# A change to a kernel

A Trainium2 kernel in raw Bass. Each change is traced through the code before it is run; then its result is given, and at the end why.

## The inputs

From the reference program:

~~~python
D_MODEL = 1024
BATCH = 1
SEQ = 256
DEPTH = 2
DEC_BATCH = 8
DEC_SEQ = 1
PAST_LEN = 2048
PAGE_SIZE = 128
SSD_HEADS = 16
SSD_HEAD_DIM = 64
SSD_INNER = SSD_HEADS * SSD_HEAD_DIM
SSD_GROUPS = 2
SSD_STATE = 128
SSD_CONV_DIM = SSD_INNER + 2 * SSD_GROUPS * SSD_STATE
CONV_WIDTH = 4
CHUNK = 128
LRU_HEADS = 16
LRU_BLOCK = 64
LRU_WIDTH = LRU_HEADS * LRU_BLOCK
LRU_C = 8.0
MIX_WIDTH = SSD_INNER + LRU_WIDTH
IN_WIDTH = SSD_INNER + SSD_CONV_DIM + SSD_HEADS + 2 * LRU_WIDTH
D_FF = 2816
N_EXPERTS = 8
TOP_K = 2
D_FF_EXPERT = 3584
N_DENSE = (DEPTH + 1) // 2
N_MOE = DEPTH // 2
EPS = 1e-6
kernel_name = "hymba_ssd_rglru_moe_step"
~~~

The reference program's inputs, by name, type and shape:

~~~text
x_prompt: float32 [1, 256, 1024]
x_sample: float32 [8, 1, 1024]
state_ssd: float32 [2, 8, 16, 64, 128]
state_ssd_conv: float32 [2, 8, 3, 1536]
state_lru: float32 [2, 8, 1024]
state_lru_conv: float32 [2, 8, 3, 1024]
ln_mix: float32 [2, 1024]
w_in: float32 [2, 1024, 4624]
ssd_conv_w: float32 [2, 4, 1536]
ssd_conv_b: float32 [2, 1536]
ssd_dt_bias: float32 [2, 16]
ssd_A_log: float32 [2, 16]
ssd_D: float32 [2, 16]
ssd_norm: float32 [2, 1024]
lru_conv_w: float32 [2, 4, 1024]
lru_conv_b: float32 [2, 1024]
lru_w_a: float32 [2, 16, 64, 64]
lru_b_a: float32 [2, 1024]
lru_w_x: float32 [2, 16, 64, 64]
lru_b_x: float32 [2, 1024]
lru_lambda: float32 [2, 1024]
lru_norm: float32 [2, 1024]
w_out: float32 [2, 2048, 1024]
ln_ffn: float32 [2, 1024]
ffn_w_gate: float32 [1, 1024, 2816]
ffn_w_up: float32 [1, 1024, 2816]
ffn_w_down: float32 [1, 2816, 1024]
moe_w_router: float32 [1, 1024, 8]
moe_w_gate: float32 [1, 8, 1024, 3584]
moe_w_up: float32 [1, 8, 1024, 3584]
moe_w_down: float32 [1, 8, 3584, 1024]
ln_final: float32 [1024]
~~~

## The kernel

This version passes the check below. Parts that the changes do not touch are left out, as marked.

~~~python
from contextlib import ExitStack
import concourse.bass as bass
from concourse import mybir
P = 128
F32 = mybir.dt.float32
I32 = mybir.dt.int32
ALU = mybir.AluOpType
ACT = mybir.ActivationFunctionType
AX = mybir.AxisListType
LAYERS = 2
D = 1024
KD = D // P
TP, NB = 256, 8
T = TP + NB
Q = 128
NC = TP // Q
HEADS, HD, GROUPS, NS = 16, 64, 2, 128
CW = 4
XBC = 1536 // P
XT = 1024 // P
IN_W = 4624
COL_Z, COL_XBC, COL_DT, COL_XL, COL_GATE = 0, 1024, 2560, 2576, 3600
FF = 2816
FT = FF // P
NE, FE = 8, 3584
STEPS = FE // 512
EPS = 1e-6
LRU_C = 8.0
BIG = 1e30
TINY = 1e-30
RING = 6
UNIT = 2048
SLOTS = P
SCATTERS = 7
PAR_LOADS = 2 * 17
SP, PE, ACTE, DVE = (mybir.EngineType.SP, mybir.EngineType.PE, mybir.EngineType.Activation, mybir.EngineType.DVE)
PASSES = 3
JOBS = NE * PASSES
PA = dict(ln_mix=0, conv_w=8, conv_b=56, ssd_norm=68, lru_norm=76, ln_ffn=84, b_a=92, b_x=100, lam=108)
PA_ROWS = 116
PB = dict(lconv_w=0, lconv_b=32, h0=40)
PB_ROWS = 104
PCOLS = PA_ROWS + PB_ROWS + 3 * 96 + 2 * 96
class BankPlan:
    def __init__(self):
        self.count = [0] * 8
        self.where = {}
    def add(self, bank, *name):
        assert name not in self.where, name
        self.where[name] = (bank, self.count[bank])
        self.count[bank] += 1
# ... lines 52 to 55 left out
    def tile(*name):
        pl.add((BA, BB)[tiles[0] % 2], *name)
        tiles[0] += 1
# ... lines 59 to 121 left out
PLAN, TILES = plan_fills()
def dense_units():
    units = []
    def proj(kind, w, l, col, m_tiles, k_parts, last):
        for m in range(0, m_tiles, 2):
            for k0, kn in k_parts:
                units.append((w, l, k0, kn, col + m * P, last(m + 1)))
    for l in range(LAYERS):
        whole = [(0, KD)]
        for kind, col, n in (("xbc", COL_XBC, XBC), ("xl", COL_XL, XT), ("z", COL_Z, XT), ("gate", COL_GATE, XT)):
            proj(kind, "w_in", l, col, n, whole, lambda m, kind=kind, l=l: (kind, l, m))
        proj("out", "w_out", l, 0, KD, [(0, 8), (8, 8)], lambda m, l=l: ("out", l, m))
        if l == 0:
            for m in range(0, FT, 2):
                units.append(("ffn_w_gate", 0, 0, KD, m * P, ("fg", m + 1)))
                units.append(("ffn_w_up", 0, 0, KD, m * P, ("fu", m + 1)))
            proj("fd", "ffn_w_down", 0, 0, KD, [(0, 8), (8, 8), (16, 6)], lambda m: ("fd", m))
    return units
UNITS = dense_units()
def unit_of(kind, l, m):
    last = {"fg": ("fg", m | 1), "fu": ("fu", m | 1), "fd": ("fd", m | 1)}.get(kind, (kind, l, m | 1))
    return [i for i, u in enumerate(UNITS) if u[5] == last]
def trunk(nc, a, o):
    with ExitStack() as ctx:
        def sb(name, shape, dt=F32):
            return ctx.enter_context(nc.sbuf_tensor(name, shape, dt))
        def sem(name):
            return ctx.enter_context(nc.semaphore(name))
        bank = [ctx.enter_context(nc.psum_tensor(f"bank{i}", [P, 512], F32)) for i in range(8)]
# ... lines 151 to 155 left out
        before = sb("before", [P, P])
# ... lines 157 to 167 left out
        decay8 = sb("decay8", [P, LAYERS, XT])
        ndecay8 = sb("ndecay8", [P, LAYERS, XT])
        w_dt = sb("w_dt", [P, KD, HEADS])
        gate_w = sb("gate_w", [P, 2, XT, P])
        wring = sb("wring", [P, RING, UNIT])
        xT = sb("xT", [P, KD, T])
        hn = sb("hn", [P, KD, T])
        rs = sb("rs", [P, 3, T])
        arena = sb("arena", [P, 27200])
        at = [0]
        def carve(*shape):
            n = 1
            for s in shape:
                n *= s
            ap = arena[:, at[0]:at[0] + n]
            at[0] += n
            names = "abcd"[:len(shape)]
            if len(shape) == 1:
                return ap
            return ap.rearrange(f"p ({' '.join(names)}) -> p {' '.join(names)}",
                                **{k: s for k, s in zip(names, shape)})
        raw_seg = at[0]
        raw = carve(XBC, T + 3)
        at[0] = raw_seg
# ... lines 192 to 195 left out
        at[0] = xlraw_at
        ig = carve(XT, T)
        at[0] = xlraw_at
        stf = carve(XT, NS)
        at[0] = xlraw_at + XT * (T + 3)
# ... lines 201 to 206 left out
        at[0] = ygl_at
# ... lines 208 to 212 left out
        at[0] = dtxe_at
# ... lines 214 to 216 left out
        at[0] = r_at
        crow = carve(XBC * P)
        at[0] = r_at + XT * T
        th_at = at[0]
        th = carve(XT, T)
        at[0] = th_at
        lrow = carve(XT * P)
        at[0] = th_at + XT * T
        sq = th
        states = carve(2, XT, NS)
        htf = carve(HEADS * HD)
        prod = htf.rearrange("p (m n) -> p m n", n=NS)
        mixer_end = at[0]
        at[0] = 0
        hid = carve(FT, T)
        silu_t = carve(2, T)
        at[0] = 0
        x_in = carve(3, D)
        par_in = carve(14, P)
        at[0] = 0
        hntok = carve(3, D)
        acc = carve(3, D)
        ysb = carve(D)
        xg = carve(2, 4, P)
        act_g = carve(2, 512)
        act_h = carve(2, 512)
        act_t = carve(2, 4, P)
        logit = carve(3, NE)
        cmp_a = carve(3, NE, NE)
        cmp_b = carve(3, NE, NE)
# ... lines 247 to 256 left out
        sct = carve(3, P)
        m1 = carve(3)
        gsum = carve(3)
        outt = carve(3, D)
        gfin = carve(D)
        ssum = carve(3)
        osc = carve(D)
        assert max(mixer_end, at[0]) <= 27200, (mixer_end, at[0])
        passes = sb("passes", [1, 2], I32)
        most = sb("most", [P, 2])
        dts = sb("dts", [HEADS, 6, T])
        DT, DTA, CUM, DEC, WDEC = 4, 5, 0, 1, 2
        sdt = sb("sdt", [HEADS, 2 * NB + 1])
        diag = sb("diag", [HEADS, HEADS])
        tok = sb("tok", [P, 7, HEADS])
        ecum = sb("ecum", [P, HEADS])
        hexp = sb("hexp", [P, XT, 2 * NB + 1])
        sdx = sb("sdx", [P, XT, NB])
        ysam = sb("ysam", [P, XT, NB])
        cs_t = sb("cs_t", [P, 2, XBC, NB])
        lam_t = sb("lam_t", [P, 4, LAYERS, XT])
        full = [sem(f"full{i}") for i in range(8)]
        evac = [sem(f"evac{i}") for i in range(8)]
        consts_ready = sem("consts_ready")
# ... lines 281 to 286 left out
        w_landed = [sem(f"w_landed{i}") for i in range(RING)]
        st_landed = [sem(f"st_landed{i}") for i in range(2)]
        st_stored = [sem(f"st_stored{i}") for i in range(2)]
        dve_step = sem("dve_step")
        act_step = sem("act_step")
# ... lines 292 to 328 left out
        hrows_out = sem("hrows_out")
# ... lines 330 to 337 left out
        selg_ready = sem("selg_ready")
        sct_zero = sem("sct_zero")
        down_done = sem("down_done")
        acc_done = sem("acc_done")
        picks_ready = sem("picks_ready")
        max_ready = sem("max_ready")
        lexp_ready = sem("lexp_ready")
# ... lines 345 to 354 left out
        def par_rows(i):
            return (PA_ROWS, PB_ROWS, 96, 96, 96, 96, 96)[i % 7]
        def st_view(t, l, b):
            return t[l, b].rearrange("(m h) p n -> (h p) m n", h=2)
        def fill(*name):
            return PLAN.where[name]
        w_view = {k: a[k].rearrange("l (k p) n -> l p k n", p=P)
                  for k in ("w_in", "w_out", "ffn_w_gate", "ffn_w_up", "ffn_w_down")}
        eg = a["moe_w_gate"].rearrange("a e (k p) n -> (a e) p k n", p=P)
        eu = a["moe_w_up"].rearrange("a e (k p) n -> (a e) p k n", p=P)
        ed = a["moe_w_down"].rearrange("a e (k p) n -> (a e) p k n", p=P)
        def col(l, table, name, i=0):
            base = 0 if table is PA else PA_ROWS
            c = base + table[name] + i
            return par[:, l, c:c + 1]
        def ssd_state_cols(l, k):
            c0 = PA_ROWS + PB_ROWS
            return par[:, l, c0:c0 + 288].rearrange("p (b k m) -> p k m b", b=NB, k=3)[:, k]
        def lru_state_cols(l, k):
            c0 = PA_ROWS + PB_ROWS + 288
            return par[:, l, c0:c0 + 192].rearrange("p (b k m) -> p k m b", b=NB, k=3)[:, k]
        moe0 = PLAN.count
        G_BANK, U_BANK, T_BANK, S_BANK = BA, BB, BN, Q0
        Y_BANKS, X_BANKS = (Q1, Q2), (Q3, Q4)
        block = ctx.enter_context(nc.Block())
        def slot_of_unit(i):
            return (i - len(UNITS)) % RING
        landed0 = [sum(slot_of_unit(i) == s for i in range(len(UNITS))) for s in range(RING)]
        @block.sync
        def _(sp):
            for i, (w, l, k0, kn, c, last) in enumerate(UNITS):
                if i >= RING:
                    b, n = fill(*UNITS[i - RING][5])
                    sp.wait_ge(full[b], n + 1)
                s = slot_of_unit(i)
                dst = wring[:, s, 0:kn * 256].rearrange("p (k n) -> p k n", k=kn)
                sp.dma_start(dst, w_view[w][l, :, k0:k0 + kn, c:c + 256]).then_inc(w_landed[s], 16)
            def load(slot, view, e, k0, kn, c, cn):
                dst = wring[:, slot, :].rearrange("p (k n) -> p k n", k=kn)
                src = view[bass.ds(e, 1), :, k0:k0 + kn, c:c + cn].rearrange("a p k n -> p (a k) n")
                sp.dma_start(dst, src).then_inc(w_landed[slot], 16)
            def load_gate(e, s):
                for i in range(2):
                    load(i, eg, e, 4 * i, 4, 512 * s, 512)
            def load_up(e, s):
                for i in range(2):
                    load(2 + i, eu, e, 4 * i, 4, 512 * s, 512)
            def load_down(e, s):
                for i in range(2):
                    load(4 + i, ed, e, 4 * s + 2 * i, 2, 0, D)
            def job(e, j, first):
                for s in range(STEPS + 1):
                    if s < STEPS:
                        if first and s == 0:
                            for i in range(2):
                                b, n = fill(*UNITS[len(UNITS) - RING + i][5])
                                sp.wait_ge(full[b], n + 1)
                            load_gate(e, s)
                            for i in range(2):
                                b, n = fill(*UNITS[len(UNITS) - RING + 2 + i][5])
                                sp.wait_ge(full[b], n + 1)
                            load_up(e, s)
                        else:
                            sp.wait_ge(full[G_BANK], moe0[G_BANK] + j * STEPS + s)
                            load_gate(e, s)
                            sp.wait_ge(full[U_BANK], moe0[U_BANK] + j * STEPS + s)
                            load_up(e, s)
                    if s > 0:
                        if first and s == 1:
                            b, n = fill(*UNITS[-1][5])
                            sp.wait_ge(full[b], n + 1)
                        else:
                            sp.wait_ge(down_done, j * STEPS + s - 1)
                        load_down(e, s - 1)
            job(0, 0, True)
            with sp.Fori(1, NE) as e:
                job(e, e, False)
            sp.wait_ge(passes_ready, 1)
            more = nc.values_load(passes[0:1, 0:1], engines=[SP], min_val=NE, max_val=JOBS)
            with nc.If(more > NE):
# ... lines 435 to 437 left out
            with nc.Else():
                sp.wait_ge(passes_ready, 1)
        @block.gpsimd
        def _(pool):
# ... lines 442 to 445 left out
            def rows(view, tile, r0, n):
                nonlocal np_loads
                pool.dma_start(par_in[r0:r0 + n, tile, :], view).then_inc(par_landed, 16)
                np_loads += 1
# ... lines 450 to 494 left out
            def load_states(l, b):
                pool.dma_start(states[:, b % 2, :, :], st_view(a["state_ssd"], l, b)
                               ).then_inc(st_landed[b % 2], 16)
# ... lines 498 to 559 left out
        def _(pe):
            def begin(*name):
                b, n = fill(*name)
                if n:
                    pe.wait_ge(evac[b], n)
                return bank[b]
            def done(ins, *name):
                ins.then_inc(full[fill(*name)[0]], 1)
            def evacuated(*name):
                b, n = fill(*name)
                pe.wait_ge(evac[b], n + 1)
            def mm(out, lhsT, rhs, start=True, stop=True):
                return nc.tensor.matmul(out, lhsT, rhs, start=start, stop=stop)
            def flip(out, in_):
                k = in_.shape[0]
                return nc.tensor.transpose(out, in_, ident[0:k, 0:k])
            def unit_landed(i):
                s = slot_of_unit(i)
                before_it = sum(slot_of_unit(x) == s for x in range(i))
                pe.wait_ge(w_landed[s], 16 * (before_it + 1))
# ... lines 580 to 594 left out
            def mean_square(name, weight, squares, ready):
                out = begin(*name)
                for i, s in enumerate(squares):
                    ready(i)
                    ins = mm(out[:, 0:T], weight, s, start=i == 0, stop=i == len(squares) - 1)
                done(ins, *name)
# ... lines 601 to 618 left out
                def normed(first, base):
                    return (lambda k: pe.wait_ge(hn_ready, base + k + 1)) if first else None
# ... lines 621 to 765 left out
            done(ins, "rank")
            def gather(bank_ready, filled):
                for i in range(2):
                    out = bank_ready(i)
                    for q in range(4):
                        d0 = (4 * i + q) * P
                        for t in range(3):
                            n = P if t < 2 else NB
                            ins = mm(out[:, q * P:(q + 1) * P], hntok[0:n, t, d0:d0 + P], sel_m[0:n, t, :],
                                     start=t == 0, stop=t == 2)
                    filled(ins, i)
            for t in range(3):
                for h in range(2):
                    evacuated("hntok", t, h)
            pe.wait_ge(selm_ready, 1)
            gather(lambda i: begin("gather", i), lambda ins, i: done(ins, "gather", i))
            def weights_landed(slot, loads):
                pe.wait_ge(w_landed[slot], 16 * (landed0[slot] + loads))
            def gate_or_up(b, slot, n):
                pe.wait_ge(evac[b], moe0[b] + n)
                for k in range(KD):
                    if k % 4 == 0:
                        weights_landed(slot + k // 4, n + 1)
                    w = wring[:, slot + k // 4, :].rearrange("p (k n) -> p k n", k=4)
                    ins = mm(bank[b][:, :], xg[:, k // 4, k % 4, :], w[:, k % 4, :],
                             start=k == 0, stop=k == KD - 1)
                ins.then_inc(full[b], 1)
            def transposes(s, n):
                pe.wait_ge(evac[U_BANK], moe0[U_BANK] + n + 1)
                pe.wait_ge(evac[T_BANK], moe0[T_BANK] + n)
                for i in range(4):
                    ins = flip(bank[T_BANK][:, i * P:(i + 1) * P], act_h[:, s % 2, i * P:(i + 1) * P])
                ins.then_inc(full[T_BANK], 1)
            def down(s, n):
                pe.wait_ge(evac[T_BANK], moe0[T_BANK] + n + 1)
                for k in range(4):
                    if k % 2 == 0:
                        weights_landed(4 + k // 2, n + 1)
                    w = wring[:, 4 + k // 2, :].rearrange("p (k n) -> p k n", k=2)
                    for h in range(2):
                        ins = mm(bank[Y_BANKS[h]][:, :], act_t[:, s % 2, k, :], w[:, k % 2, 512 * h:512 * h + 512],
                                 start=s == 0 and k == 0, stop=s == STEPS - 1 and k == 3)
                ins.then_inc(down_done, 1)
            def scatter(p, n):
                t, h = p // 2, p % 2
                rows = P if t < 2 else NB
                pe.wait_ge(evac[S_BANK], moe0[S_BANK] + n)
                mm(bank[S_BANK][0:rows, :], sct[:, t, 0:rows], ysb[:, 512 * h:512 * h + 512]
                   ).then_inc(full[S_BANK], 1)
            def job(j):
                for s in range(STEPS):
                    n = j * STEPS + s
                    if s == 0:
                        for b in X_BANKS:
                            pe.wait_ge(evac[b], moe0[b] + j)
                    gate_or_up(G_BANK, 0, n)
                    if s > 0:
                        transposes(s - 1, n - 1)
                    gate_or_up(U_BANK, 2, n)
                    if s == 1:
                        pe.wait_ge(ysb_ready, 2 * j + 1)
                    if s > 0:
                        down(s - 1, n - 1)
                        scatter(s - 1, j * SCATTERS + s - 1)
                transposes(STEPS - 1, j * STEPS + STEPS - 1)
                pe.wait_ge(selm_ready, j + 2)
                def ready(i):
                    b = X_BANKS[i]
                    pe.wait_ge(evac[b], moe0[b] + j)
                    return bank[b]
                gather(ready, lambda ins, i: ins.then_inc(full[X_BANKS[i]], 1))
                pe.wait_ge(selg_ready, j + 1)
                pe.wait_ge(evac[S_BANK], moe0[S_BANK] + j * SCATTERS + 6)
                for t in range(3):
                    n = P if t < 2 else NB
                    ins = flip(bank[S_BANK][:, t * P:t * P + n], sel_g[0:n, t, :])
                ins.then_inc(full[S_BANK], 1)
                down(STEPS - 1, j * STEPS + STEPS - 1)
            pe.wait_ge(sct_zero, 1)
            with pe.Fori(0, NE) as j:
                job(j)
# ... lines 847 to 857 left out
        def _(act):
            def filled(*name):
                b, n = fill(*name)
                act.wait_ge(full[b], n + 1)
                return bank[b]
            def evacd(ins, *name):
                ins.then_inc(evac[fill(*name)[0]], 1)
            def evacuated(*name):
                b, n = fill(*name)
                act.wait_ge(evac[b], n + 1)
            def f(out, in_, fn=ACT.Copy, **kw):
                return nc.scalar.activation(out, in_, fn, **kw)
            def rms(name, i):
                out = filled(*name)
                evacd(f(rs[:, i, :], out[:, 0:T], ACT.Sqrt, bias=eps[:, :]), *name)
# ... lines 873 to 882 left out
            for l in range(LAYERS):
# ... lines 884 to 953 left out
                act.wait_ge(ylru_ready, l + 1)
                f(rg[:, :, :], ygl[:, :, :], ACT.Square).then_inc(lsq_ready, 1)
                for g in range(GROUPS):
                    rms(("ssd_norm", l, g), g)
# ... lines 958 to 961 left out
                for m in range(KD):
                    evacuated("out", l, m)
                    f(sq[:, m], xT[:, m], ACT.Square).then_inc(sq_ready, 1)
                rms(("ln_ffn", l), 0)
                if l == 0:
                    for m in range(FT):
                        evacd(f(silu_t[:, m % 2, :], filled("fg", m)[:, 0:T], ACT.Silu), "fg", m)
                    for m in range(KD):
                        evacuated("fd", m)
                        f(sq[:, m], xT[:, m], ACT.Square).then_inc(sq_ready, 1)
            for t in range(3):
                n = P if t < 2 else NB
                for h in range(2):
                    evacd(f(acc[0:n, t, 512 * h:512 * h + 512], filled("xtokf", t, h)[0:n, :]), "xtokf", t, h)
            act.wait_ge(max_ready, 1)
            f(ex[:, :, :], ex[:, :, :], ACT.Exp).then_inc(lexp_ready, 1)
            def job(j):
                for s in range(STEPS + 1):
                    n = j * STEPS + s
                    if s < STEPS:
                        act.wait_ge(full[G_BANK], moe0[G_BANK] + n + 1)
                        f(act_g[:, s % 2, :], bank[G_BANK][:, :], ACT.Silu).then_inc(evac[G_BANK], 1)
                    if s > 0:
                        act.wait_ge(full[T_BANK], moe0[T_BANK] + n)
                        f(act_t[:, (s - 1) % 2].rearrange("p k n -> p (k n)"), bank[T_BANK][:, :]
                          ).then_inc(evac[T_BANK], 1)
                act.wait_ge(down_done, j * STEPS + STEPS)
                for h in range(2):
                    f(ysb[:, 512 * h:512 * h + 512], bank[Y_BANKS[h]][:, :]).then_inc(ysb_ready, 1)
            with act.Fori(0, NE) as j:
                job(j)
            act.wait_ge(passes_ready, 1)
            jobs = nc.values_load(passes[0:1, 0:1], engines=[ACTE], min_val=NE, max_val=JOBS)
            with nc.If(jobs > NE):
                with act.Fori(NE, JOBS) as j:
                    job(j)
            with nc.Else():
                act.wait_ge(passes_ready, 1)
            act.wait_ge(hrows_out, LAYERS * 32)
            for t in range(3):
                n = P if t < 2 else NB
                act.wait_ge(acc_done, 2 * t + 2)
                f(outt[0:n, t, :], acc[0:n, t, :], ACT.Square, accum_out=ssum[0:n, t:t + 1]).then_inc(act_step, 1)
                act.wait_ge(act_step, 2 * t + 1)
                f(ssum[0:n, t:t + 1], ssum[0:n, t:t + 1], ACT.Sqrt, scale=1.0 / D, bias=eps[0:n, :]
                  ).then_inc(act_step, 1)
        @block.vector
        def _(dve):
            steps = [0]
            V = nc.vector
            def link(ins):
                steps[0] += 1
                ins.then_inc(dve_step, 1)
                dve.wait_ge(dve_step, steps[0])
            def filled(*name):
                b, n = fill(*name)
                dve.wait_ge(full[b], n + 1)
                return bank[b]
            def evacd(ins, *name):
                ins.then_inc(evac[fill(*name)[0]], 1)
            def evacuated(*name):
                b, n = fill(*name)
                dve.wait_ge(evac[b], n + 1)
            def stt(out, in0, scalar, in1, op0=ALU.mult, op1=ALU.add):
                return V.scalar_tensor_tensor(out=out, in0=in0, scalar=scalar, in1=in1, op0=op0, op1=op1)
            def tt(out, in0, in1, op):
                return V.tensor_tensor(out, in0, in1, op)
            def over(ap, *shape):
                return ap.unsqueeze(len(ap.shape)).broadcast_to(list(ap.shape) + list(shape))
            def softplus_tail(u, w, lw):
                link(V.tensor_scalar(w, w, -1.0, TINY, ALU.add, ALU.add))
                link(V.reciprocal(w, w))
                link(stt(lw, lw, TINY, w, ALU.add, ALU.mult))
                link(tt(lw, lw, u, ALU.mult))
# ... lines 1036 to 1059 left out
            def normed(name, l, gain):
                evacuated(*name)
                link(V.reciprocal(rs[:, 0, :], rs[:, 0, :]))
                for k in range(KD):
                    stt(hn[:, k, :], xT[:, k, :], col(l, PA, gain, k), rs[:, 0, :], ALU.mult, ALU.mult
                        ).then_inc(hn_ready, 1)
            def conv(l, src, dst, table, w, b, tiles, m):
                link(V.tensor_scalar(dst[:, m, 0:TP], src[:, m, 0:TP], col(l, table, w, m), col(l, table, b, m),
                                     ALU.mult, ALU.add))
                for k in range(1, CW):
                    ins = stt(dst[:, m, 0:TP], src[:, m, k:k + TP], col(l, table, w, k * tiles + m), dst[:, m, 0:TP])
                    if k < CW - 1:
                        link(ins)
                ins.then_inc(conv_ready, 1)
            def conv_sample(l, src, dst, table, w, b, tiles, state):
                c0 = (0 if table is PA else PA_ROWS)
                cols = lambda name, i: par[:, l, c0 + table[name] + i:c0 + table[name] + i + tiles]
                t0, t1 = cs_t[:, 0, 0:tiles, :], cs_t[:, 1, 0:tiles, :]
                link(tt(t0, state(l, 0), over(cols(w, 0), NB), ALU.mult))
                for k in range(1, CW):
                    x = state(l, k) if k < CW - 1 else src[:, :, 3 + TP:3 + T]
                    link(tt(t1, x, over(cols(w, k * tiles), NB), ALU.mult))
                    link(tt(t0, t0, t1, ALU.add))
                tt(dst[:, :, TP:T], t0, over(cols(b, 0), NB), ALU.add).then_inc(conv_ready, 1)
# ... lines 1084 to 1255 left out
                    evacd(V.tensor_copy(hntok[0:n, t, 512 * h:512 * h + 512], filled("hntok", t, h)[0:n, :]),
                          "hntok", t, h)
# ... lines 1258 to 1281 left out
            dve.wait_ge(sct_zero, 1)
            def choose(j, first=False):
                for i, table in enumerate((slot_of, picked_of, gate_of)):
                    ins = V.tensor_copy(cur[:, i, :].unsqueeze(1), table[:, bass.ds(j, 1), :])
                ins.then_inc(cur_ready, 1)
                dve.wait_ge(cur_ready, j + 1)
                for t in range(3):
                    ins = V.tensor_scalar(sel_m[:, t, :], iota[:, :], cur[:, 0, t:t + 1], cur[:, 1, t:t + 1],
                                          ALU.is_equal, ALU.mult)
                ins.then_inc(selm_ready, 1)
            def gated(j):
                dve.wait_ge(selm_ready, j + 1)
                for t in range(3):
                    ins = V.tensor_scalar(sel_g[:, t, :], sel_m[:, t, :], cur[:, 2, t:t + 1], None, ALU.mult)
                ins.then_inc(selg_ready, 1)
            choose(0, True)
            gated(0)
            for i in range(2):
                evacd(V.tensor_copy(xg[:, i].rearrange("p k n -> p (k n)"), filled("gather", i)[:, :]), "gather", i)
            def add_back(p, n):
                t, h = p // 2, p % 2
                rows = P if t < 2 else NB
                dve.wait_ge(full[S_BANK], moe0[S_BANK] + n + 1)
                v = acc[0:rows, t, 512 * h:512 * h + 512]
                return tt(v, v, bank[S_BANK][0:rows, :], ALU.add)
            def job(j):
                for s in range(STEPS):
                    n = j * STEPS + s
                    dve.wait_ge(evac[G_BANK], moe0[G_BANK] + n + 1)
                    dve.wait_ge(full[U_BANK], moe0[U_BANK] + n + 1)
                    tt(act_h[:, s % 2, :], act_g[:, s % 2, :], bank[U_BANK][:, :], ALU.mult
                       ).then_inc(evac[U_BANK], 1)
                    if s > 0:
                        add_back(s - 1, j * SCATTERS + s - 1).then_inc(evac[S_BANK], 1)
                    if s == 3:
                        choose(j + 1)
                for i, b in enumerate(X_BANKS):
                    dve.wait_ge(full[b], moe0[b] + j + 1)
                    V.tensor_copy(xg[:, i].rearrange("p k n -> p (k n)"), bank[b][:, :]).then_inc(evac[b], 1)
                dve.wait_ge(full[S_BANK], moe0[S_BANK] + j * SCATTERS + 7)
                V.tensor_copy(sct[:, 0:2, :], bank[S_BANK][:, 0:2 * P].rearrange("p (t n) -> p t n", t=2))
                V.tensor_copy(sct[:, 2, 0:NB], bank[S_BANK][:, 2 * P:2 * P + NB]).then_inc(evac[S_BANK], 1)
                gated(j + 1)
            for t in range(3):
                for h in range(2):
                    evacuated("xtokf", t, h)
# ... lines 1328 to 1335 left out
            for p in range(6):
                add_back(p, jobs * SCATTERS + p).then_inc(acc_done, 1)
                if p < 5:
                    V.tensor_copy(scratch1[:, :], eps[:, :]).then_inc(evac[S_BANK], 1)
            dve.wait_ge(gfin_landed, 16)
            for t in range(3):
# ... lines 1342 to 1346 left out
_INS = ['x_prompt', 'x_sample', 'state_ssd', 'state_ssd_conv', 'state_lru', 'state_lru_conv', 'ln_mix', 'w_in',
# ... lines 1348 to 1350 left out
_OUTS = [(1, TP, D), (NB, 1, D), (LAYERS, 1, HEADS, HD, NS), (LAYERS, 1, 3, 1536), (LAYERS, 1, D),
         (LAYERS, 1, 3, D), (LAYERS, NB, HEADS, HD, NS), (LAYERS, NB, 3, 1536), (LAYERS, NB, D), (LAYERS, NB, 3, D)]
def kernel(**inputs):
# ... lines 1354 to 1357 left out
    arrays, ins, outs = {}, {}, []
    for name in _INS:
        v = _np.ascontiguousarray(inputs[name])
        arrays[f"in_{name}"] = v
        ins[name] = nc.dram_tensor(f"in_{name}", v.shape, mybir.dt.from_np(v.dtype), kind="ExternalInput").ap()
    for i, shape in enumerate(_OUTS):
        outs.append(nc.dram_tensor(f"out_{i}", shape, F32, kind="ExternalOutput").ap())
# ... lines 1365 to 1368 left out
~~~

## The check

Each version is built for the chip and then run in the instruction-level simulator with its race detector on. The run must end, and the outputs must be finite and agree with the reference within bounds. A version can fail by a data race, a semaphore race, a deadlock, NaN or inf, wrong values, a read of memory that it has not written, or a refusal by the build. The simulator fills memory that was never written with NaN and refuses most reads of bytes that still belong to an earlier tile. The race detector takes semaphore waits and drains, with what follows from them, as order. Queue order serves between TensorE's matmuls and transposes, except in the row-tile case below; on another engine it does not order a compute instruction's write after an earlier compute instruction's read, whatever the distance. It also counts as data races, when nothing orders them, two engines on one PSUM bank and 32-partition quadrant, reads included; two matmuls from different row tiles of one tiling mode into one bank and quadrant; and two Pool instructions in which different Q7 cores both read or both write the same 16 partitions, the cores being counted from each operand's start partition. A wait on an engine's compute instruction covers its earlier compute instructions. Most reads of SBUF or PSUM bytes last written under another tensor's name are refused, padding included.

## Change 1, to the kernel above

~~~diff
--- before.py
+++ after.py
@@ -3,6 +3,7 @@
 from concourse import mybir
 P = 128
 F32 = mybir.dt.float32
+F32R = mybir.dt.float32r
 I32 = mybir.dt.int32
 ALU = mybir.AluOpType
 ACT = mybir.ActivationFunctionType
@@ -30,6 +31,7 @@
 TINY = 1e-30
 RING = 6
 UNIT = 2048
+SPLITS = 3
 SLOTS = P
 SCATTERS = 7
 PAR_LOADS = 2 * 17
@@ -138,6 +140,17 @@
             proj("fd", "ffn_w_down", 0, 0, KD, [(0, 8), (8, 8), (16, 6)], lambda m: ("fd", m))
     return units
 UNITS = dense_units()
+def expert_stream():
+    out = []
+    for s in range(STEPS + 1):
+        if s < STEPS:
+            out += [("g", s, 0), ("g", s, 1), ("u", s, 0), ("u", s, 1)]
+        if s > 0:
+            out += [("d", s - 1, 0), ("d", s - 1, 1)]
+    return out
+STREAM = expert_stream()
+PER_JOB = len(STREAM)
+assert PER_JOB % RING == 0 and PER_JOB % SPLITS == 0
 def unit_of(kind, l, m):
     last = {"fg": ("fg", m | 1), "fu": ("fu", m | 1), "fd": ("fd", m | 1)}.get(kind, (kind, l, m | 1))
     return [i for i, u in enumerate(UNITS) if u[5] == last]
@@ -168,18 +181,33 @@
         decay8 = sb("decay8", [P, LAYERS, XT])
         ndecay8 = sb("ndecay8", [P, LAYERS, XT])
         w_dt = sb("w_dt", [P, KD, HEADS])
-        gate_w = sb("gate_w", [P, 2, XT, P])
         wring = sb("wring", [P, RING, UNIT])
-        xT = sb("xT", [P, KD, T])
-        hn = sb("hn", [P, KD, T])
         rs = sb("rs", [P, 3, T])
-        arena = sb("arena", [P, 27200])
+        passes = sb("passes", [1, 2], I32)
+        most = sb("most", [P, 2])
+        dts = sb("dts", [HEADS, 6, T])
+        DT, DTA, CUM, DEC, WDEC = 4, 5, 0, 1, 2
+        sdt = sb("sdt", [HEADS, 2 * NB + 1])
+        diag = sb("diag", [HEADS, HEADS])
+        tok = sb("tok", [P, 7, HEADS])
+        ecum = sb("ecum", [P, HEADS])
+        hexp = sb("hexp", [P, XT, 2 * NB + 1])
+        sdx = sb("sdx", [P, XT, NB])
+        ysam = sb("ysam", [P, XT, NB])
+        cs_t = sb("cs_t", [P, 2, XBC, NB])
+        lam_t = sb("lam_t", [P, 4, LAYERS, XT])
+        mixer_ctx = ExitStack()
+        arena = mixer_ctx.enter_context(nc.sbuf_tensor("arena", [P, 27200], F32))
+        hn = mixer_ctx.enter_context(nc.sbuf_tensor("hn", [P, KD, T], F32))
+        gate_w = mixer_ctx.enter_context(nc.sbuf_tensor("gate_w", [P, 2, XT, P], F32))
+        xT = mixer_ctx.enter_context(nc.sbuf_tensor("xT", [P, KD, T], F32))
         at = [0]
+        space = [arena]
         def carve(*shape):
             n = 1
             for s in shape:
                 n *= s
-            ap = arena[:, at[0]:at[0] + n]
+            ap = space[0][:, at[0]:at[0] + n]
             at[0] += n
             names = "abcd"[:len(shape)]
             if len(shape) == 1:
@@ -226,21 +254,22 @@
         states = carve(2, XT, NS)
         htf = carve(HEADS * HD)
         prod = htf.rearrange("p (m n) -> p m n", n=NS)
-        mixer_end = at[0]
+        assert at[0] <= 27200, at[0]
         at[0] = 0
         hid = carve(FT, T)
         silu_t = carve(2, T)
         at[0] = 0
         x_in = carve(3, D)
         par_in = carve(14, P)
+        mixer_ctx.close()
+        moe_arena = sb("moe_arena", [P, 13300])
+        space[0] = moe_arena
         at[0] = 0
         hntok = carve(3, D)
         acc = carve(3, D)
         ysb = carve(D)
-        xg = carve(2, 4, P)
         act_g = carve(2, 512)
         act_h = carve(2, 512)
-        act_t = carve(2, 4, P)
         logit = carve(3, NE)
         cmp_a = carve(3, NE, NE)
         cmp_b = carve(3, NE, NE)
@@ -257,24 +286,14 @@
         sct = carve(3, P)
         m1 = carve(3)
         gsum = carve(3)
-        outt = carve(3, D)
+        outt = hntok
         gfin = carve(D)
         ssum = carve(3)
-        osc = carve(D)
-        assert max(mixer_end, at[0]) <= 27200, (mixer_end, at[0])
-        passes = sb("passes", [1, 2], I32)
-        most = sb("most", [P, 2])
-        dts = sb("dts", [HEADS, 6, T])
-        DT, DTA, CUM, DEC, WDEC = 4, 5, 0, 1, 2
-        sdt = sb("sdt", [HEADS, 2 * NB + 1])
-        diag = sb("diag", [HEADS, HEADS])
-        tok = sb("tok", [P, 7, HEADS])
-        ecum = sb("ecum", [P, HEADS])
-        hexp = sb("hexp", [P, XT, 2 * NB + 1])
-        sdx = sb("sdx", [P, XT, NB])
-        ysam = sb("ysam", [P, XT, NB])
-        cs_t = sb("cs_t", [P, 2, XBC, NB])
-        lam_t = sb("lam_t", [P, 4, LAYERS, XT])
+        square_t = carve(D)
+        assert at[0] <= 13300, at[0]
+        xg_hi, xg_lo = (sb(n, [P, 2, 4 * P], F32R) for n in ("xg_hi", "xg_lo"))
+        at_hi, at_lo = (sb(n, [P, 2, 4 * P], F32R) for n in ("at_hi", "at_lo"))
+        w_hi, w_lo = (sb(n, [P, SPLITS, UNIT], F32R) for n in ("w_hi", "w_lo"))
         full = [sem(f"full{i}") for i in range(8)]
         evac = [sem(f"evac{i}") for i in range(8)]
         consts_ready = sem("consts_ready")
@@ -338,6 +357,11 @@
         selg_ready = sem("selg_ready")
         sct_zero = sem("sct_zero")
         down_done = sem("down_done")
+        split_used = sem("split_used")
+        hi_ready = sem("hi_ready")
+        lo_ready = sem("lo_ready")
+        at_hi_ready = sem("at_hi_ready")
+        xg_hi_ready = sem("xg_hi_ready")
         acc_done = sem("acc_done")
         picks_ready = sem("picks_ready")
         max_ready = sem("max_ready")
@@ -393,39 +417,17 @@
                 dst = wring[:, slot, :].rearrange("p (k n) -> p k n", k=kn)
                 src = view[bass.ds(e, 1), :, k0:k0 + kn, c:c + cn].rearrange("a p k n -> p (a k) n")
                 sp.dma_start(dst, src).then_inc(w_landed[slot], 16)
-            def load_gate(e, s):
-                for i in range(2):
-                    load(i, eg, e, 4 * i, 4, 512 * s, 512)
-            def load_up(e, s):
-                for i in range(2):
-                    load(2 + i, eu, e, 4 * i, 4, 512 * s, 512)
-            def load_down(e, s):
-                for i in range(2):
-                    load(4 + i, ed, e, 4 * s + 2 * i, 2, 0, D)
             def job(e, j, first):
-                for s in range(STEPS + 1):
-                    if s < STEPS:
-                        if first and s == 0:
-                            for i in range(2):
-                                b, n = fill(*UNITS[len(UNITS) - RING + i][5])
-                                sp.wait_ge(full[b], n + 1)
-                            load_gate(e, s)
-                            for i in range(2):
-                                b, n = fill(*UNITS[len(UNITS) - RING + 2 + i][5])
-                                sp.wait_ge(full[b], n + 1)
-                            load_up(e, s)
-                        else:
-                            sp.wait_ge(full[G_BANK], moe0[G_BANK] + j * STEPS + s)
-                            load_gate(e, s)
-                            sp.wait_ge(full[U_BANK], moe0[U_BANK] + j * STEPS + s)
-                            load_up(e, s)
-                    if s > 0:
-                        if first and s == 1:
-                            b, n = fill(*UNITS[-1][5])
-                            sp.wait_ge(full[b], n + 1)
-                        else:
-                            sp.wait_ge(down_done, j * STEPS + s - 1)
-                        load_down(e, s - 1)
+                for p, (mat, s, h) in enumerate(STREAM):
+                    if first and p < RING:
+                        b, n = fill(*UNITS[len(UNITS) - RING + p][5])
+                        sp.wait_ge(full[b], n + 1)
+                    else:
+                        sp.wait_ge(lo_ready, j * PER_JOB + p - RING + 1)
+                    if mat == "d":
+                        load(p % RING, ed, e, 4 * s + 2 * h, 2, 0, D)
+                    else:
+                        load(p % RING, eg if mat == "g" else eu, e, 4 * h, 4, 512 * s, 512)
             job(0, 0, True)
             with sp.Fori(1, NE) as e:
                 job(e, e, False)
@@ -779,32 +781,37 @@
                     evacuated("hntok", t, h)
             pe.wait_ge(selm_ready, 1)
             gather(lambda i: begin("gather", i), lambda ins, i: done(ins, "gather", i))
-            def weights_landed(slot, loads):
-                pe.wait_ge(w_landed[slot], 16 * (landed0[slot] + loads))
-            def gate_or_up(b, slot, n):
+            def product(out, a_hi, a_lo, slot, cols, start, stop):
+                for i, (x, w) in enumerate(((a_hi, w_hi), (a_lo, w_hi), (a_hi, w_lo))):
+                    ins = mm(out, x, w[:, slot, cols], start=start and i == 0, stop=stop and i == 2)
+                return ins
+            def gate_or_up(b, j, p, n):
                 pe.wait_ge(evac[b], moe0[b] + n)
-                for k in range(KD):
-                    if k % 4 == 0:
-                        weights_landed(slot + k // 4, n + 1)
-                    w = wring[:, slot + k // 4, :].rearrange("p (k n) -> p k n", k=4)
-                    ins = mm(bank[b][:, :], xg[:, k // 4, k % 4, :], w[:, k % 4, :],
-                             start=k == 0, stop=k == KD - 1)
-                ins.then_inc(full[b], 1)
+                for h in range(2):
+                    pe.wait_ge(lo_ready, j * PER_JOB + p + h + 1)
+                    for k in range(4):
+                        c = slice(k * P, (k + 1) * P)
+                        ins = product(bank[b][:, :], xg_hi[:, h, c], xg_lo[:, h, c], (p + h) % SPLITS,
+                                      slice(512 * k, 512 * k + 512), h == 0 and k == 0, h == 1 and k == 3)
+                    ins.then_inc(split_used if h == 0 else full[b], 1)
             def transposes(s, n):
                 pe.wait_ge(evac[U_BANK], moe0[U_BANK] + n + 1)
                 pe.wait_ge(evac[T_BANK], moe0[T_BANK] + n)
                 for i in range(4):
                     ins = flip(bank[T_BANK][:, i * P:(i + 1) * P], act_h[:, s % 2, i * P:(i + 1) * P])
                 ins.then_inc(full[T_BANK], 1)
-            def down(s, n):
+            def down(s, j, p, n):
                 pe.wait_ge(evac[T_BANK], moe0[T_BANK] + n + 1)
                 for k in range(4):
                     if k % 2 == 0:
-                        weights_landed(4 + k // 2, n + 1)
-                    w = wring[:, 4 + k // 2, :].rearrange("p (k n) -> p k n", k=2)
+                        pe.wait_ge(lo_ready, j * PER_JOB + p + k // 2 + 1)
+                    c = slice(k * P, (k + 1) * P)
                     for h in range(2):
-                        ins = mm(bank[Y_BANKS[h]][:, :], act_t[:, s % 2, k, :], w[:, k % 2, 512 * h:512 * h + 512],
-                                 start=s == 0 and k == 0, stop=s == STEPS - 1 and k == 3)
+                        ins = product(bank[Y_BANKS[h]][:, :], at_hi[:, s % 2, c], at_lo[:, s % 2, c],
+                                      (p + k // 2) % SPLITS, slice(1024 * (k % 2) + 512 * h, 1024 * (k % 2) + 512 * h + 512),
+                                      s == 0 and k == 0, s == STEPS - 1 and k == 3)
+                    if k == 1:
+                        ins.then_inc(split_used, 1)
                 ins.then_inc(down_done, 1)
             def scatter(p, n):
                 t, h = p // 2, p % 2
@@ -818,14 +825,14 @@
                     if s == 0:
                         for b in X_BANKS:
                             pe.wait_ge(evac[b], moe0[b] + j)
-                    gate_or_up(G_BANK, 0, n)
+                    gate_or_up(G_BANK, j, STREAM.index(("g", s, 0)), n)
                     if s > 0:
                         transposes(s - 1, n - 1)
-                    gate_or_up(U_BANK, 2, n)
+                    gate_or_up(U_BANK, j, STREAM.index(("u", s, 0)), n)
                     if s == 1:
                         pe.wait_ge(ysb_ready, 2 * j + 1)
                     if s > 0:
-                        down(s - 1, n - 1)
+                        down(s - 1, j, STREAM.index(("d", s - 1, 0)), n - 1)
                         scatter(s - 1, j * SCATTERS + s - 1)
                 transposes(STEPS - 1, j * STEPS + STEPS - 1)
                 pe.wait_ge(selm_ready, j + 2)
@@ -840,7 +847,7 @@
                     n = P if t < 2 else NB
                     ins = flip(bank[S_BANK][:, t * P:t * P + n], sel_g[0:n, t, :])
                 ins.then_inc(full[S_BANK], 1)
-                down(STEPS - 1, j * STEPS + STEPS - 1)
+                down(STEPS - 1, j, STREAM.index(("d", STEPS - 1, 0)), j * STEPS + STEPS - 1)
             pe.wait_ge(sct_zero, 1)
             with pe.Fori(0, NE) as j:
                 job(j)
@@ -969,26 +976,63 @@
                     for m in range(KD):
                         evacuated("fd", m)
                         f(sq[:, m], xT[:, m], ACT.Square).then_inc(sq_ready, 1)
+            def high_part(i):
+                return f(xg_hi[:, i], bank[X_BANKS[i]][:, :]).then_inc(xg_hi_ready, 1)
             for t in range(3):
                 n = P if t < 2 else NB
                 for h in range(2):
                     evacd(f(acc[0:n, t, 512 * h:512 * h + 512], filled("xtokf", t, h)[0:n, :]), "xtokf", t, h)
             act.wait_ge(max_ready, 1)
             f(ex[:, :, :], ex[:, :, :], ACT.Exp).then_inc(lexp_ready, 1)
-            def job(j):
-                for s in range(STEPS + 1):
+            for i in range(2):
+                filled("gather", i)
+                high_part(i)
+            def used(j, p):
+                if p < 0:
+                    j, p = j - 1, p + PER_JOB
+                mat, s, h = STREAM[p]
+                n = j * STEPS + s + 1
+                if h == 0:
+                    act.wait_ge(split_used, j * (PER_JOB // 2) + p // 2 + 1)
+                elif mat == "d":
+                    act.wait_ge(down_done, n)
+                else:
+                    b = G_BANK if mat == "g" else U_BANK
+                    act.wait_ge(full[b], moe0[b] + n)
+            def split(j, p, first=False):
+                if not first:
+                    used(j, p - SPLITS)
+                slot = p % RING
+                act.wait_ge(w_landed[slot], 16 * (landed0[slot] + j * (PER_JOB // RING) + p // RING + 1))
+                f(w_hi[:, p % SPLITS, :], wring[:, slot, :]).then_inc(hi_ready, 1)
+            def job(j, first_split=0):
+                for p in range(PER_JOB + SPLITS):
+                    if p < PER_JOB:
+                        if p >= first_split:
+                            split(j, p)
+                    else:
+                        used(j, p - SPLITS)
+                    if p < SPLITS:
+                        continue
+                    mat, s, h = STREAM[p - SPLITS]
                     n = j * STEPS + s
-                    if s < STEPS:
-                        act.wait_ge(full[G_BANK], moe0[G_BANK] + n + 1)
+                    if (mat, h) == ("g", 1):
+                        if s > 0:
+                            act.wait_ge(full[T_BANK], moe0[T_BANK] + n)
+                            f(at_hi[:, (s - 1) % 2], bank[T_BANK][:, :]).then_inc(at_hi_ready, 1)
                         f(act_g[:, s % 2, :], bank[G_BANK][:, :], ACT.Silu).then_inc(evac[G_BANK], 1)
-                    if s > 0:
-                        act.wait_ge(full[T_BANK], moe0[T_BANK] + n)
-                        f(act_t[:, (s - 1) % 2].rearrange("p k n -> p (k n)"), bank[T_BANK][:, :]
-                          ).then_inc(evac[T_BANK], 1)
-                act.wait_ge(down_done, j * STEPS + STEPS)
+                    if (mat, s, h) == ("d", STEPS - 2, 1):
+                        act.wait_ge(full[T_BANK], moe0[T_BANK] + n + 2)
+                        f(at_hi[:, (STEPS - 1) % 2], bank[T_BANK][:, :]).then_inc(at_hi_ready, 1)
+                        for i, b in enumerate(X_BANKS):
+                            act.wait_ge(full[b], moe0[b] + j + 1)
+                            high_part(i)
                 for h in range(2):
                     f(ysb[:, 512 * h:512 * h + 512], bank[Y_BANKS[h]][:, :]).then_inc(ysb_ready, 1)
-            with act.Fori(0, NE) as j:
+            for p in range(SPLITS):
+                split(0, p, first=True)
+            job(0, first_split=SPLITS)
+            with act.Fori(1, NE) as j:
                 job(j)
             act.wait_ge(passes_ready, 1)
             jobs = nc.values_load(passes[0:1, 0:1], engines=[ACTE], min_val=NE, max_val=JOBS)
@@ -1001,7 +1045,7 @@
             for t in range(3):
                 n = P if t < 2 else NB
                 act.wait_ge(acc_done, 2 * t + 2)
-                f(outt[0:n, t, :], acc[0:n, t, :], ACT.Square, accum_out=ssum[0:n, t:t + 1]).then_inc(act_step, 1)
+                f(square_t[0:n, :], acc[0:n, t, :], ACT.Square, accum_out=ssum[0:n, t:t + 1]).then_inc(act_step, 1)
                 act.wait_ge(act_step, 2 * t + 1)
                 f(ssum[0:n, t:t + 1], ssum[0:n, t:t + 1], ACT.Sqrt, scale=1.0 / D, bias=eps[0:n, :]
                   ).then_inc(act_step, 1)
@@ -1297,31 +1341,53 @@
             choose(0, True)
             gated(0)
             for i in range(2):
-                evacd(V.tensor_copy(xg[:, i].rearrange("p k n -> p (k n)"), filled("gather", i)[:, :]), "gather", i)
+                dve.wait_ge(xg_hi_ready, i + 1)
+                evacd(tt(xg_lo[:, i], filled("gather", i)[:, :], xg_hi[:, i].bitcast(F32), ALU.subtract), "gather", i)
             def add_back(p, n):
                 t, h = p // 2, p % 2
                 rows = P if t < 2 else NB
                 dve.wait_ge(full[S_BANK], moe0[S_BANK] + n + 1)
                 v = acc[0:rows, t, 512 * h:512 * h + 512]
                 return tt(v, v, bank[S_BANK][0:rows, :], ALU.add)
+            def split(j, p):
+                dve.wait_ge(hi_ready, j * PER_JOB + p + 1)
+                tt(w_lo[:, p % SPLITS, :], wring[:, p % RING, :], w_hi[:, p % SPLITS, :].bitcast(F32), ALU.subtract
+                   ).then_inc(lo_ready, 1)
+            def low_part(s, n):
+                dve.wait_ge(at_hi_ready, n + 1)
+                tt(at_lo[:, s % 2], bank[T_BANK][:, :], at_hi[:, s % 2].bitcast(F32), ALU.subtract
+                   ).then_inc(evac[T_BANK], 1)
             def job(j):
-                for s in range(STEPS):
+                for p in range(PER_JOB + SPLITS):
+                    if p < PER_JOB:
+                        split(j, p)
+                    if p < SPLITS:
+                        continue
+                    mat, s, h = STREAM[p - SPLITS]
                     n = j * STEPS + s
-                    dve.wait_ge(evac[G_BANK], moe0[G_BANK] + n + 1)
-                    dve.wait_ge(full[U_BANK], moe0[U_BANK] + n + 1)
-                    tt(act_h[:, s % 2, :], act_g[:, s % 2, :], bank[U_BANK][:, :], ALU.mult
-                       ).then_inc(evac[U_BANK], 1)
-                    if s > 0:
-                        add_back(s - 1, j * SCATTERS + s - 1).then_inc(evac[S_BANK], 1)
-                    if s == 3:
+                    if (mat, h) == ("g", 1) and s > 0:
+                        low_part(s - 1, n - 1)
+                    if (mat, h) == ("u", 1):
+                        dve.wait_ge(evac[G_BANK], moe0[G_BANK] + n + 1)
+                        dve.wait_ge(full[U_BANK], moe0[U_BANK] + n + 1)
+                        tt(act_h[:, s % 2, :], act_g[:, s % 2, :], bank[U_BANK][:, :], ALU.mult
+                           ).then_inc(evac[U_BANK], 1)
+                    if (mat, h) == ("d", 1) and s < STEPS - 1:
+                        add_back(s, j * SCATTERS + s).then_inc(evac[S_BANK], 1)
+                    if (mat, s, h) == ("d", 2, 1):
                         choose(j + 1)
-                for i, b in enumerate(X_BANKS):
-                    dve.wait_ge(full[b], moe0[b] + j + 1)
-                    V.tensor_copy(xg[:, i].rearrange("p k n -> p (k n)"), bank[b][:, :]).then_inc(evac[b], 1)
-                dve.wait_ge(full[S_BANK], moe0[S_BANK] + j * SCATTERS + 7)
-                V.tensor_copy(sct[:, 0:2, :], bank[S_BANK][:, 0:2 * P].rearrange("p (t n) -> p t n", t=2))
-                V.tensor_copy(sct[:, 2, 0:NB], bank[S_BANK][:, 2 * P:2 * P + NB]).then_inc(evac[S_BANK], 1)
-                gated(j + 1)
+                    if (mat, s, h) == ("d", STEPS - 2, 1):
+                        low_part(STEPS - 1, n + 1)
+                        for i, b in enumerate(X_BANKS):
+                            dve.wait_ge(xg_hi_ready, 2 * j + 2 + i + 1)
+                            tt(xg_lo[:, i], bank[b][:, :], xg_hi[:, i].bitcast(F32), ALU.subtract
+                               ).then_inc(evac[b], 1)
+                        dve.wait_ge(full[S_BANK], moe0[S_BANK] + j * SCATTERS + 7)
+                        V.tensor_copy(sct[:, 0:2, :], bank[S_BANK][:, 0:2 * P].rearrange("p (t n) -> p t n", t=2))
+                        V.tensor_copy(sct[:, 2, 0:NB], bank[S_BANK][:, 2 * P:2 * P + NB]).then_inc(evac[S_BANK], 1)
+                        gated(j + 1)
+            for q in range(2):
+                dve.wait_ge(st_stored[q], LAYERS * 64)
             for t in range(3):
                 for h in range(2):
                     evacuated("xtokf", t, h)
~~~

### Trace

1. The hunks, in order.
- Constants: `F32R`, `SPLITS = 3`, and `STREAM` with `PER_JOB`.
- Memory: `arena`, `hn`, `gate_w`, `xT` go into `mixer_ctx`, which closes before `moe_arena`, `xg_hi/lo`, `at_hi/lo`, `w_hi/lo` are made. `outt` becomes `hntok`, `square_t` is new, `osc` goes.
- Semaphores: `split_used`, `hi_ready`, `lo_ready`, `at_hi_ready`, `xg_hi_ready`.
- SP: one stream of loads, gated by `lo_ready`.
- PE: three products per old matmul. `down` and `gate_or_up` take stream positions.
- ACT: makes high parts, activations and `ysb`; squares go to `square_t`.
- DVE: makes low parts, the rest of the job in stream order, and an added `st_stored` wait.

2. Stream counts. s=0 gives 4 entries (0-3), s=1..6 give 6 each (4-39), s=7 gives 2 (40, 41). `PER_JOB` is 42, divisible by 6 and 3. Slot and split indices therefore repeat in each job.

3. Does SP refill a ring slot too early? The dense unit `len(UNITS)-6+p` has slot p, so p<6 waits for that slot's last reader. Position 6 waits `lo_ready >= 1`, the DVE read of slot 0. That read waited on `hi_ready`, ACT's read of the same slot. Position 41 waits for 36. In job 1, p=0 waits 42-6+1=37, which is position 36 again, in slot 0. Landing counts are `landed0 + 7j + p//6 + 1`; at p=41, j=0 that is 7, and job 1 begins at 8. Both ends agree.

4. Are split buffers overwritten early? ACT at p=3 calls `used(0,0)`, `split_used >= 1`, incremented by the first half of G(0). At p=4, `used(0,1)` waits `full[G_BANK]` at moe0+1. At p=11, position 8 is d0 of step 0: `split_used >= 5`. PE order is G0, U0, G1, U1, D0, so D0's mid increment is the fifth. Across a job, `used(j,-3)` becomes position 39 of job j-1, d1 of step 5, `down_done >= 7(j-1)+6`. DVE's write of `w_lo` follows `hi_ready`, hence ACT's same wait. DVE's read of `w_hi` precedes `lo_ready`, which PE awaited. Both directions are ordered.

5. Can the engines lock? In a middle step s=3, g0..d1 are 16..21. PE's G(3) needs lo 17 and 18. ACT and DVE split up to 20 before consuming position 17. ACT then waits T for step 2; PE's transposes need `evac[U_BANK]` from DVE's consumption of u1 at 13, already passed. U(3) needs lo 19 and 20, already issued. D(2) needs 21 and 22; DVE's `low_part` comes after split 20, then split 21, 22 as PE frees slots. Split 21 needs position 18 used, the first half of U(3), which PE reaches without it. No cycle arises.

6. The last step. At loop p=42 ACT needs `down_done >= 7j+6`, given by D(5). T then needs 7j+7, given by `transposes(6)`, which waits for DVE's consumption of 37 at p=40. Gather needs `selm_ready >= j+2`, given by `choose(j+1)` at (d,2,1). S needs `7j+6` evacuations: the sixth `add_back` is at (d,5,1), before `low_part(6)`. The reverse transposes need `selg_ready >= j+1`, given previously. D(6) needs lo 41 and 42, whose splits need 37 and 38 used: both done. ACT finally gets `down_done >= 7j+7` and writes `ysb`. The next job waits 2(j+1)+1 before D(0) restarts the Y banks. It closes.

7. Double buffers and banks. ACT writes `at_hi` of step s-1 after T fills; PE issued D(s-3) earlier, and a wait on PE covers earlier instructions. `act_g` of step s follows PE's transposes of s-2, which awaited DVE's read. For T and X, PE fills, ACT reads, then DVE reads after `at_hi_ready` or `xg_hi_ready`, and only DVE evacuates. The values 2j+2+i+1 start from the two initial increments. ACT reading bank T and DVE are thus never concurrent, which the Trainium skill's PSUM page requires per bank and quadrant.

8. Operands. Each product pairs F32R with F32R, out [128,512] fp32, one bank. `start` is set only on the first of three, so accumulation follows the PSUM page's `first_mm` rule. Each low part reads one PSUM tensor at most. All `xg`, `at`, `w` bytes are written whole under their new names: 512 columns per half and 2048 per split, before PE's `lo_ready` or `evac` waits. The high+low scheme drops only lo*lo, so values stay close.

9. Does the initial `high_part` read the right bank? It reads `bank[X_BANKS[i]]` after `filled("gather", i)`. Whether that fill is in Q3/Q4 lies in `plan_fills`, partly left out; no verdict rests on it.

10. Space. Old group: 108800+8448+8192+8448 = 133888 bytes. New: 53200+8192+8192+49152 = 118736 bytes. It fits. If placed in sequence, the new tensors end inside `gate_w` (117248..125440) and never reach `xT`, which the `xtokf` transposes still read. `w_lo` slot 2 covers `hn`; DVE writes it only after evacuating `hntok` and after `evacuated("xtokf", ...)`.

11. Do output DMAs still read the old arena? `states` and `htf` are carved last. With the end near 27200 floats, `states` begins near 24128, inside `w_lo` (about 23540..29684). DVE alone writes `w_lo`, and the new `st_stored` wait at `LAYERS*64` (four stores per parity per layer, 16 each) stands ahead of the loops. ACT's `w_hi` (about 17396..23540) then covers `r`/`crow` and `th`/`lrow`. `sq = th` is rewritten by ACT late in each layer, so `lrow`'s store must precede that if the old code was ordered. The `crow` ordering is in lines left out.

12. `hrows_out` is awaited by ACT only near the end, while ACT writes `xg_hi` at about floats 13300..14324 and `w_hi` much earlier. Does the row buffer lie there? Its carve and its other waits are left out, so this stays open as the main risk. In the printed lines nothing places it there.

13. The tail. `square_t` is rewritten after `act_step >= 2t+1`, which covers the earlier square. `outt = hntok` is written by DVE after its last `xg_hi_ready` wait, and ACT raises that only after its `full[b]` wait on the X banks, so PE's gather has read it.

14. Weighing: counts, buffers and operands close in every printed place. The riskiest new access is ACT's and DVE's writing of split buffers over mixer bytes, closed for `states` by `dve.wait_ge(st_stored[q], LAYERS * 64)`. A data race with an output-row DMA is the leading alternative. The forecast is a pass, with that reserve.

Verdict before the run: it passes the check (chance of passing: 66 in 100).

### Result

The version failed with a data race.

~~~text
RaceCondition: Single-core race (core 0)
WRITE(at_hi) without proper synchronization with prior op READ(arena) that updates hrows_out to 48, but this WRITE only waited on hrows_out >= 32. The prior op is SDMA packets on SWDGE queue 0 (qPoolDynamic) engines 0,1,2,3,4,5,6,7,8,9,10,11,12,13,14,15 (#96 on engine 0).
Prior Instruction I-1328 :  PL DMACopy wait:S[evac6]>=17 out=[dt.float32@out_4_set+1024:[[64, 16], [1, 1], [1, 64]]] in=[dt.float32@arena_set+15736:[[27200, 1], [64, 16], [1, 64]]] queue=qPoolDynamic mode=Copy oob_is_err=True cce_op=AluOpType.bypass single_packet=False ant_dge_precooked=False  update:S[hrows_out]+=16
Current Instruction I-6367 : ACT Activation wait:S[full2]>=23 out=[dt.float32r@at_hi_set:[[1024, 128], [1, 512]]] in=[dt.float32@bank2_set:[[512, 128], [1, 512]], 0, 1, 0] func=ActivationFunctionType.Copy  update:S[at_hi_ready]++1
~~~

## Trying a fix

Step 12 raised this risk but looked at `xg_hi` and `w_hi`: `at_hi`, about floats 15348 to 16372, overlaps the layer-1 DMA's source from 15736 to 16760. The write was ordered only after `hrows_out` 32, not 48; ACT's wait for 64 stands after the jobs. Moved before them, it also orders DVE's `at_lo`.

~~~diff
--- before.py
+++ after.py
@@ -985,4 +985,5 @@
             act.wait_ge(max_ready, 1)
             f(ex[:, :, :], ex[:, :, :], ACT.Exp).then_inc(lexp_ready, 1)
+            act.wait_ge(hrows_out, LAYERS * 32)
             for i in range(2):
                 filled("gather", i)
@@ -1042,5 +1043,4 @@
             with nc.Else():
                 act.wait_ge(passes_ready, 1)
-            act.wait_ge(hrows_out, LAYERS * 32)
             for t in range(3):
                 n = P if t < 2 else NB
~~~

All row stores are awaited before ACT's first `at_hi` write, and DVE's `at_lo` follows through `at_hi_ready`. The total of 64 is the count the kernel already used. A deadlock would need a row store that waits for an expert job, which is unlikely. The initial `w_hi` and `w_lo` writes precede the reported one and raised no race. A later fault, such as the moved `gfin` load in left-out lines, is the main reserve. Chance of passing: 77 in 100.

The patched version passed the check.

The pass bears out the moved wait and shows no second fault in the check; the patched version was not run on a chip. The patch cures the fault. It gives up some overlap: the first `high_part` writes, which end near float 14324, now wait too. "All row stores are awaited" goes too far: `hrows_out` covers the stores that raise it, and any stores of `crow` and `lrow` are in left-out lines. The stores that raise `hrows_out` are left out too, so that none of them waits for an expert job is shown only by the run's end. The float positions of the new tensors rest on step 10's placement in sequence; the message itself gives the source's offset and the overlap.

## Why change 1 failed

The deciding rule is in the check: only waits and drains give order here, so a wait that stands later protects nothing written earlier. Before the change, `act_t` ended at float 11264, below the rows, and the wait stood before `outt` was written. On a chip the Trainium skill's DMA page gives the completion semaphore as the ordering available, so wrong state values are possible there (not run).

The trace in hindsight. Step 12 fell short. It named the exact wait and left it open, closing with "In the printed lines nothing places it there". It listed only `xg_hi` and `w_hi` as ACT's early writes and omitted `at_hi`, although step 7 had followed that write. Step 14 then forecast a pass although that carve was unseen, and wrongly named the split buffers, not `at_hi`, as the riskiest new access.

The printed code gave the hint: the old wait stood before ACT's write of `outt`, a late carve of the same arena. The change moved `outt` onto `hntok` and put new tensors from float 13300 upwards, several of them written by ACT, leaving the wait behind them. The row buffer's exact place was not printed.

Step 11 placed `states` near 24128 only by assuming that the mixer carve ends near 27200. The patched version passed with no `st_stored` wait added on ACT, whose `w_hi` ends near 23540.

Step 10 is incomplete: `w_lo` slot 1 (about 25588 to 27636) also enters `hn` at 27200, and slot 2 (about 27636 to 29684) runs past `hn` into `gate_w`.

To carry over. When a change reuses an arena's bytes for new tensors, list every access that may still be using the old bytes, stores included, and check that each engine's first write to bytes it touches is ordered after its completion, by a wait of that engine or through another engine's semaphore. A wait left in front of a buffer that has moved is the place to start.
